# A change to a kernel

A Trainium2 kernel in raw Bass. Each change is traced through the code before it is run; then its result is given, and at the end why.

## The inputs

From the reference program:

~~~python
D_MODEL = 1024
BATCH = 1
SEQ = 256
DEPTH = 2
N_MIXERS = 2
N_CONV_LAYERS = (DEPTH + 1) // 2
N_LRU_LAYERS = DEPTH // 2
CONF_KERNEL = 31
D_RNN = D_MODEL
LRU_HEADS = 4
LRU_HEAD_DIM = D_RNN // LRU_HEADS
LRU_CONV = 4
LRU_C = 8.0
N_GROUPS = 4
EXPERTS_PER_GROUP = 8
N_EXPERTS = N_GROUPS * EXPERTS_PER_GROUP
TOP_K = 2
D_EXPERT = 512
ROW_BLOCK = 256
EPS = 1e-6
kernel_name = "hybrid_conformer_rglru_hmoe_adaln"
~~~

The reference program's inputs, by name, type and shape:

~~~text
x: float32 [1, 256, 1024]
c: float32 [1, 1024]
ada_w: float32 [2, 1024, 6144]
ada_b: float32 [2, 6144]
norm1_g: float32 [2, 1024]
norm2_g: float32 [2, 1024]
cm_w1: float32 [1, 1024, 2048]
cm_b1: float32 [1, 2048]
cm_dw: float32 [1, 31, 1024]
cm_dwb: float32 [1, 1024]
cm_ln_g: float32 [1, 1024]
cm_ln_b: float32 [1, 1024]
cm_w2: float32 [1, 1024, 1024]
cm_b2: float32 [1, 1024]
rg_wy: float32 [1, 1024, 1024]
rg_by: float32 [1, 1024]
rg_wx: float32 [1, 1024, 1024]
rg_bx: float32 [1, 1024]
rg_cw: float32 [1, 4, 1024]
rg_cb: float32 [1, 1024]
rg_wa: float32 [1, 4, 256, 256]
rg_ba: float32 [1, 4, 256]
rg_wi: float32 [1, 4, 256, 256]
rg_bi: float32 [1, 4, 256]
rg_lambda: float32 [1, 1024]
rg_wo: float32 [1, 1024, 1024]
rg_bo: float32 [1, 1024]
moe_wg: float32 [2, 1024, 4]
moe_bg: float32 [2, 4]
moe_wr: float32 [2, 1024, 32]
moe_br: float32 [2, 32]
moe_w_gate: float32 [2, 32, 1024, 512]
moe_w_up: float32 [2, 32, 1024, 512]
moe_w_down: float32 [2, 32, 512, 1024]
fin_ada_w: float32 [1024, 2048]
fin_ada_b: float32 [2048]
fin_g: float32 [1024]
~~~

## The kernel

This version passes the check below. Parts that the changes do not touch are left out, as marked.

~~~python
from contextlib import ExitStack
import concourse.bass as bass
from concourse import mybir
F32 = mybir.dt.float32
I32 = mybir.dt.int32
ALU = mybir.AluOpType
ACT = mybir.ActivationFunctionType
AX = mybir.AxisListType
P = 128
T = 256
TT = T // P
D = 1024
DC = D // P
EPS = 1e-6
TAPS = 31
LTAPS = 4
HEADS = 4
NG, NE = 4, 32
# ... lines 19 to 21 left out
SLOTS = 64
NSUB = P // SLOTS
MAXB = NE + (2 * T - NE) // SLOTS
MAXP = -(-MAXB // NSUB)
BIG = 1e30
GELU_A, GELU_B = 0.044715, 1.5957691216057308
PAR_A = {"n1": 0, "n2": 16, "fin": 32, "b1": 40, "dwb": 56, "lng": 64, "lnb": 72, "b2": 80, "c": 88}
PAR_B = {"by": 128, "bx": 136, "cb": 144, "ba": 152, "bi": 160, "lam": 168, "bo": 176, "cw": 184}
PAR_ADA = 256
# ... lines 31 to 33 left out
def dw_col(k, c):
    r = k * DC + c
    return PAR_DW + (r if r < DW_ROWS else P + r - DW_ROWS)
class Link:
    def __init__(self, eng, sem, base=0):
        self.eng, self.sem, self.base, self.n = eng, sem, base, 0
# ... lines 40 to 43 left out
def trunk(nc, x, c, ada_w, ada_b, norm1_g, norm2_g, cm_w1, cm_b1, cm_dw, cm_dwb, cm_ln_g, cm_ln_b,
# ... lines 45 to 48 left out
    with ctx:
        def sb(name, shape, dt=F32):
            return ctx.enter_context(nc.sbuf_tensor(name, shape, dt))
        def sem(name):
            return ctx.enter_context(nc.semaphore(name))
        ps = ctx.enter_context(nc.psum_tensor("ps", [P, 8, 512], F32))
        wbuf = sb("wbuf", [P, 24 * 1024])
        adabuf = sb("adabuf", [P, 2, 4, D])
        wab = sb("wab", [P, 2, HEADS, 2, 256])
        X = sb("X", [P, DC, T])
        H = sb("H", [P, DC, T])
        B = sb("B", [P, DC, T])
        C = sb("C", [P, DC, T])
# ... lines 62 to 68 stand in the diff
        brow = sb("brow", [1, 2, NG + NE])
        cb32 = sb("cb32", [P, DC, 32])
        rs = sb("rs", [P, T])
        gs = sb("gs", [P, DC])
        small = sb("small", [P, 8, DC])
        ident = sb("ident", [P, P])
        onesd = sb("onesd", [P, P])
        ones = sb("ones", [P, P])
        upper = sb("upper", [P, P])
        sel = sb("sel", [P, 1])
# ... lines 79 to 81 left out
        blk = sb("blk", [P, 2 * MAXP])
# ... lines 83 to 86 left out
        cnt = sb("cnt", [P, 4, NE])
        cmp3 = C[:, 0:5, :].rearrange("p c t -> p (c t)").rearrange("p (b e) -> p b e", e=NE)
# ... lines 89 to 96 stand in the diff
                              for i in range(3))
        scat = sg[:, 0, :]
        w1 = wbuf[:, 0:16384].rearrange("p (k n) -> p k n", k=DC)
        w2 = wbuf[:, 16384:24576].rearrange("p (k n) -> p k n", k=DC)
        rgw = [wbuf[:, i * 8192:(i + 1) * 8192].rearrange("p (k n) -> p k n", k=DC) for i in range(3)]
        vconf = V[:, :].rearrange("p (c t) -> p c t", c=DC)
# ... lines 103 to 110 left out
        xin = wbuf[:, 0:TT * D].rearrange("p (a d) -> p a d", a=TT)
# ... lines 112 to 114 left out
        s_x = sem("s_x")
# ... lines 116 to 118 left out
        s_wx, s_wy, s_wo, s_wab = sem("s_wx"), sem("s_wy"), sem("s_wo"), sem("s_wab")
# ... lines 120 to 124 left out
        dve_link = sem("dve_link")
        sel_ready = sem("sel_ready")
# ... lines 127 to 140 stand in the diff
        gb_ready = sem("gb_ready")
        mixer_read = sem("mixer_read")
        ux_mm, ux_ready, u_ready = sem("ux_mm"), sem("ux_ready"), sem("u_ready")
        q_mm, q_ready, g_in, g_sig, y_ready = sem("q_mm"), sem("q_ready"), sem("g_in"), sem("g_sig"), sem("y_ready")
        gate_mm, rg_ready, ta_ready, nk_in, nk_exp, nk_ln, nk_ready = (sem(n) for n in (
            "gate_mm", "rg_ready", "ta_ready", "nk_in", "nk_exp", "nk_ln", "nk_ready"))
        hs_ready = sem("hs_ready")
# ... lines 148 to 165 left out
        moe = [Moe(0), Moe(1)]
        def pcol(off, n=1):
            return par[:, off:off + n]
        def mcol(part, ch):
            return mod[:, part * DC + ch:part * DC + ch + 1]
# ... lines 171 to 174 left out
        def conv(g, link, ch, done):
            acc = B[:, ch, :]
            link(g.tensor_scalar(acc, vconf[:, ch, 0:T], pcol(dw_col(0, ch)), pcol(PAR_A["dwb"] + ch),
                                 ALU.mult, ALU.add))
            for k in range(1, TAPS):
                ins = g.scalar_tensor_tensor(out=acc, in0=vconf[:, ch, k:k + T], scalar=pcol(dw_col(k, ch)),
                                             in1=acc, op0=ALU.mult, op1=ALU.add)
                if k < TAPS - 1:
                    link(ins)
                else:
                    ins.then_inc(done, 1)
        block = ctx.enter_context(nc.Block())
        @block.sync
        def _(sp):
            def ada_load(part):
                src = ada_src(part).rearrange("(k p) n -> p k n", p=P)
                for h in range(2):
                    sp.wait_ge(ada_used, 2 * part + h + 1)
# ... lines 193 to 234 stand in the diff
                sp.dma_start(out[0, a * P:(a + 1) * P, :], htok[:, a, :]).then_inc(s_out, 16)
            sp.wait_ge(s_out, 16 * TT)
        @block.gpsimd
        def _(pool):
# ... lines 239 to 246 left out
            g.memset(onesd[:], 1.0 / D).then_inc(consts, 1)
            kw = dict(allow_small_or_imprecise_dtypes=True)
            g.iota(iota0[:], [[1, P]], base=0, channel_multiplier=0, **kw).then_inc(consts, 1)
            g.iota(iota1[:], [[1, P]], base=P, channel_multiplier=0, **kw).then_inc(consts, 1)
            g.iota(rev[:], [[-1, NE]], base=NE, channel_multiplier=0, **kw).then_inc(consts, 1)
# ... lines 252 to 257 stand in the diff
                link(g.tensor_tensor(sg[:, :, :], y, y, ALU.mult))
                link(g.tensor_scalar(sg[:, :, :], sg[:, :, :], GELU_A, 1.0, ALU.mult, ALU.add))
# ... lines 260 to 264 left out
        def _(act):
# ... lines 266 to 290 left out
                act.dma_start(wgr[:, l, :, NG:], moe_wr[l].rearrange("(k p) g -> p k g", p=P)).then_inc(s_router, 16)
            act.dma_start(brow[0:1, :, 0:NG], moe_bg.rearrange("(a l) g -> a l g", a=1)).then_inc(s_router, 16)
# ... lines 293 to 313 stand in the diff
                for n in range(DC):
                    act.wait_ge(o_mm, (k * DC + n) // 2 + 1)
                    if n == 0:
# ... lines 317 to 325 stand in the diff
            act.wait_ge(nk_exp, 2)
            a.activation(small[:, 5, :], small[:, 4, :], ACT.Ln).then_inc(nk_ln, 1)
            for m in range(DC):
                act.wait_ge(glu_mm, m + 1)
                if m >= 2:
# ... lines 331 to 349 stand in the diff
                act.wait_ge(ge_in, 2 * l + 2)
                a.activation(r1[:, 7, :], r1[:, 5, :], ACT.Exp).then_inc(ge_ready, 1)
            def tokens(l):
                act.wait_ge(ht_mm, 2 * l + 2)
                a.activation(htok[:, 1, :], ps[:, 2:4, :].rearrange("p b n -> p (b n)"), ACT.Copy).then_inc(ht_act, 1)
            def experts(l):
                m = moe[l]
                act.wait_ge(route_ready, l + 1)
                passes = act.value_load(tab[0:1, 0:1], min_val=1, max_val=MAXP)
                act.wait_ge(m.gath, 1)
                a.activation(xg[:, 0:4, :], ps[:, 6, :].rearrange("p (k s) -> p k s", k=4), ACT.Copy).then_inc(m.xga, 1)
                act.wait_ge(m.dnd, 1)
                act.sem_inc(m.dna, 1)
                with act.Fori(0, passes) as i:
                    act.wait_ge(m.used[1], i + 2)
                    act.wait_ge(m.hid, i + 1)
                    a.activation(sigb, ps[:, 4, :], ACT.Sigmoid).then_inc(m.sig, 1)
                    act.wait_ge(m.gath, i + 2)
                    a.activation(xg[:, 0:4, :], ps[:, 6, :].rearrange("p (k s) -> p k s", k=4), ACT.Copy).then_inc(m.xga, 1)
                    act.wait_ge(m.ht_mm, i + 1)
                    a.activation(hidT, ps[:, 4, :].rearrange("p (c s) -> p c s", c=FC), ACT.Copy).then_inc(m.ht, 1)
                    act.wait_ge(m.used[5], i + 2)
# ... lines 372 to 389 stand in the diff
            for h in range(HEADS):
                act.wait_ge(gate_mm, h + 1)
                act.wait_ge(u_ready, DC)
                for j in range(2):
                    n = 2 * h + j
                    a.activation(Dd[:, n, :], ps[:, 2 * (h % 2), j * T:(j + 1) * T], ACT.Sigmoid,
                                 bias=pcol(PAR_B["ba"] + n)).then_inc(rg_ready, 1)
                    a.activation(vflat[:, n, :], ps[:, 2 * (h % 2) + 1, j * T:(j + 1) * T], ACT.Sigmoid,
                                 bias=pcol(PAR_B["bi"] + n)).then_inc(rg_ready, 1)
            act.wait_ge(nk_ready, 1)
            act.wait_ge(rg_ready, 4 * HEADS)
            for n in range(DC):
                a.activation(H[:, n, :], Dd[:, n, :], ACT.Tanh, scale=small[:, 2, n:n + 1]).then_inc(ta_ready, 1)
                act.wait_ge(ta_ready, 2 * n + 1)
                a.activation(Dd[:, n, :], Dd[:, n, :], ACT.Exp, scale=small[:, 2, n:n + 1]).then_inc(ta_ready, 1)
# ... lines 405 to 419 stand in the diff
        def _(dve):
            v = nc.vector
            link = Link(dve, dve_link)
            def bc(t):
# ... lines 424 to 429 stand in the diff
                v.tensor_copy(par[:, i * P:i * P + PAR_TILES[i]],
                              ps[:, 4 + n % 4, 0:PAR_TILES[i]]).then_inc(par_ready, 1)
            dve.wait_ge(csig, 1)
# ... lines 433 to 472 stand in the diff
            v.tensor_tensor(small[:, 2, :], lam, small[:, 4, :], ALU.max).then_inc(nk_in, 1)
            link(v.tensor_scalar(small[:, 6, :], small[:, 4, :], 0.0, None, ALU.max))
            dve.wait_ge(nk_exp, 1)
            v.tensor_scalar(small[:, 4, :], small[:, 3, :], 1.0, None, ALU.add).then_inc(nk_exp, 1)
# ... lines 477 to 488 left out
            for m in range(DC):
# ... lines 490 to 514 stand in the diff
            def route(l):
# ... lines 516 to 562 left out
                link(v.tensor_tensor(cnt[:, 3, :], cnt[:, 2, :], cnt[:, 1, :], ALU.subtract))
                link(v.tensor_tensor(cmp3[:, :, :], cnt[:, 2, :].rearrange("p (o e) -> p o e", o=1).to_broadcast([P, 2 * MAXP, NE]),
# ... lines 565 to 572 stand in the diff
                for a in range(TT):
                    link(v.scalar_tensor_tensor(out=r32[:, 5, a, :], in0=cnt[:, 3, :], scalar=float(SLOTS),
# ... lines 575 to 578 left out
            def experts(l):
# ... lines 580 to 602 left out
                with dve.Fori(0, passes) as i:
# ... lines 604 to 617 left out
                    dve.wait_ge(m.used[3], i + 2)
# ... lines 619 to 622 left out
                    v.tensor_copy(scat[:, :], ps[:, 5, 0:T]).then_inc(m.sc, 1)
# ... lines 624 to 645 stand in the diff
                link(v.tensor_scalar(acc, vlru[:, n, 0:T], pcol(PAR_B["cw"] + n), pcol(PAR_B["cb"] + n),
                                     ALU.mult, ALU.add))
                for k in range(1, LTAPS):
                    ins = v.scalar_tensor_tensor(out=acc, in0=vlru[:, n, k:k + T], scalar=pcol(PAR_B["cw"] + k * DC + n),
# ... lines 650 to 664 left out
            for h in range(HEADS):
                two = slice(2 * h, 2 * h + 2)
                t = H[:, two, :]
                dve.wait_ge(b_ready, h + 1)
                link(v.tensor_tensor(t, t, vflat[:, two, :], ALU.mult))
                link(v.tensor_tensor(t, t, C[:, two, :], ALU.mult))
# ... lines 671 to 684 stand in the diff
        def _(pe):
            mm = nc.tensor.matmul
# ... lines 687 to 692 stand in the diff
                if q == 4:
# ... lines 694 to 711 stand in the diff
                        for j in range(4):
                            last = mm(ps[32 * j:32 * j + 32, 6 + n, :], cb32[:, 4 * h + j, :],
# ... lines 714 to 769 stand in the diff
                           start=(k == 0), stop=False, **kw)
                    last = mm(ps[:, 5, a * (NG + NE):(a + 1) * (NG + NE)], ones[0:1, :], brow[0:1, l, :],
                              start=False, stop=True, **kw)
                last.then_inc(lg_mm, 1)
                for a in range(TT):
                    for ch in range(DC):
# ... lines 776 to 781 stand in the diff
                mm(ps[:, 5, P + NE:P + 2 * NE], ones[:], mask[:, 0, :], start=True, stop=False, **kw)
                mm(ps[:, 5, P + NE:P + 2 * NE], upper[:], mask[:, 1, :], start=False, stop=True, **kw)
                mm(ps[:, 5, P + 2 * NE:P + 3 * NE], ones[:], mask[:, 0, :], start=True, stop=False, **kw)
                mm(ps[:, 5, P + 2 * NE:P + 3 * NE], ones[:], mask[:, 1, :], start=False, stop=True, **kw).then_inc(rank_mm, 1)
            def experts(l):
# ... lines 787 to 798 left out
                def scatter():
                    for ch in range(DC):
# ... lines 801 to 806 stand in the diff
                    mm(ps[:, b, :], scat[:, 0:P], htok[:, 0, 0:512], start=True, stop=False, **kw)
                pe.wait_ge(route_ready, l + 1)
                passes = pe.value_load(tab[0:1, 0:1], min_val=1, max_val=MAXP)
                with pe.Fori(0, passes) as i:
                    pe.wait_ge(m.xga, i + 1)
                    pe.wait_ge(m.xgd, i + 1)
                    pe.wait_ge(m.sc, i + 1)
# ... lines 814 to 820 stand in the diff
                                last = mm(ps[SLOTS * j:SLOTS * (j + 1), bank, :],
                                          xg[:, 4 * h + k, SLOTS * j:SLOTS * (j + 1)], wbuf[:, o:o + F],
                                          start=(h == 0 and k == 0), stop=(h == 1 and k == 3), **kw)
                        last.then_inc(m.used[ph], 1)
# ... lines 825 to 837 left out
                    pe.wait_ge(m.xga, i + 2)
# ... lines 839 to 845 stand in the diff
                                    o = ((4 + h) * NSUB + j) * 2048 + k * D + n * 512
# ... lines 847 to 849 left out
                        last.then_inc(m.used[4 + h], 1)
                pe.wait_ge(m.sc, passes + 1)
                pe.wait_ge(m.dna, passes + 1)
                pe.wait_ge(m.dnd, passes + 1)
                scatter().then_inc(m.y, 1)
            route(0)
            experts(0)
# ... lines 857 to 871 stand in the diff
                if h < 2:
# ... lines 873 to 875 left out
                for w in range(2):
                    for j in range(2):
                        for k in range(2):
# ... lines 879 to 905 stand in the diff
        "moe_w_up", "moe_w_down", "fin_ada_w", "fin_ada_b", "fin_g"]
def kernel(**inputs):
    import numpy as _np
# ... lines 909 to 915 stand in the diff
        arrays[f"in_{name}"] = a
# ... lines 917 to 921 left out
~~~

## The check

Each version is built for the chip and then run in the instruction-level simulator with its race detector on. The run must end, and the outputs must be finite and agree with the reference within bounds. A version can fail by a data race, a semaphore race, a deadlock, NaN or inf, wrong values, a read of memory that it has not written, or a refusal by the build. The simulator fills memory that was never written with NaN and refuses most reads of bytes that still belong to an earlier tile.

## Change 1, to the kernel above

~~~diff
--- before.py
+++ after.py
@@ -62,7 +62,9 @@
         Dd = sb("Dd", [P, DC, T])
         V = sb("V", [P, DC * (T + TAPS - 1)])
         sg = sb("sg", [P, 2, T])
-        rowsum = wab[:, 0, 0:2, :, :].rearrange("p h i j -> p (h i j)")
+        rowsum = sb("rowsum", [P, D])
+        modraw = sb("modraw", [P, 14 * DC])
+        diag = sb("diag", [P, NDIAG, P])
         par = sb("par", [P, 5 * P])
         mod = sb("mod", [P, 14 * DC])
         wgr = sb("wgr", [P, 2, DC, NG + NE])
@@ -89,8 +91,8 @@
         dflat = Dd[:, :, :].rearrange("p c t -> p (c t)")
         r32 = dflat[:, 0:6 * TT * NE].rearrange("p (i a e) -> p i a e", i=6, a=TT)
         dfree = 6 * TT * NE
-        tabf = sb("tabf", [P, 2 * MAXP + 1])
-        tab = sb("tab", [1, 2 * MAXP + 4], I32)
+        tabf = sb("tabf", [P, 4 * MAXP])
+        tab = sb("tab", [1, 4 * MAXP + 2], I32)
         gslot = sb("gslot", [P, 2, TT])
         gw = sb("gw", [P, 2, TT])
         pick, gate1, gate2 = (dflat[:, dfree + i * TT * P:dfree + (i + 1) * TT * P].rearrange("p (a s) -> p a s", a=TT)
@@ -127,14 +129,15 @@
         par_mm, par_ready = sem("par_mm"), sem("par_ready")
         x_mm, x_ready = sem("x_mm"), sem("x_ready")
         csig, cact = sem("csig"), sem("cact")
-        rows_ready, cols_mm, mod_ready = sem("rows_ready"), sem("cols_mm"), sem("mod_ready")
+        rows_ready, cols_mm, cols_ready, mod_ready = sem("rows_ready"), sem("cols_mm"), sem("cols_ready"), sem("mod_ready")
         sq_ready, ms_mm, xn_ready, h_ready = sem("sq_ready"), sem("ms_mm"), sem("xn_ready"), sem("h_ready")
         gs_ready = sem("gs_ready")
         inv_ready, root_ready, ln_inv, ln_root = sem("inv_ready"), sem("root_ready"), sem("ln_inv"), sem("ln_root")
         b2_ready, b_ready = sem("b2_ready"), sem("b_ready")
         glu_mm, sg_ready, v_ready = sem("glu_mm"), sem("sg_ready"), sem("v_ready")
         pad_ready = sem("pad_ready")
-        conv_dve = sem("conv_dve")
+        conv_dve, conv_mm, conv_pe = sem("conv_dve"), sem("conv_mm"), sem("conv_pe")
+        diag_ready, diag_used = sem("diag_ready"), sem("diag_used")
         mean_mm, cen_ready, csq_ready, var_mm, z_ready = sem("mean_mm"), sem("cen_ready"), sem("csq_ready"), sem("var_mm"), sem("z_ready")
         zs_ready, act_in = sem("zs_ready"), sem("act_in")
         o_mm, o_ready = sem("o_mm"), sem("o_ready")
@@ -193,42 +196,73 @@
                     sp.dma_start(adabuf[:, h, :, :], src[:, 4 * h:4 * h + 4, :]).then_inc(ada_landed[h], 16)
             def rows(w):
                 return w.rearrange("(k p) n -> p k n", p=P)
+            def experts_src(l):
+                return [w[l].rearrange("e (p k) f -> (e p) (k f)", p=P) for w in (moe_w_gate, moe_w_up, moe_w_down)]
+            def guess(l, matrix):
+                for h in range(2):
+                    for j in range(NSUB):
+                        slot = (2 * matrix + h) * NSUB + j
+                        sp.dma_start(wbuf[:, slot * 2048:(slot + 1) * 2048],
+                                     experts_src(l)[matrix][j * P:(j + 1) * P, h * 2048:(h + 1) * 2048]
+                                     ).then_inc(moe[l].landed[slot], 16)
             sp.dma_start(xin, x[0].rearrange("(a p) d -> p a d", p=P)).then_inc(s_x, 16)
-            for part in range(2):
-                ada_load(part)
-            sp.wait_ge(x_mm, 1)
+            ada_load(0)
+            ada_load(1)
+            sp.wait_ge(x_mm, DC // 2)
             sp.dma_start(w1, rows(cm_w1[0])).then_inc(s_w1, 16)
+            ada_load(2)
             sp.dma_start(w2, rows(cm_w2[0])).then_inc(s_w2, 16)
-            for part in range(2, 8):
-                ada_load(part)
+            ada_load(3)
+            ada_load(4)
+            sp.wait_ge(glu_mm, DC)
+            guess(0, 0)
+            guess(0, 1)
+            ada_load(5)
+            ada_load(6)
+            ada_load(7)
+            sp.wait_ge(o_mm, DC // 2)
+            guess(0, 2)
             def experts(l):
                 m = moe[l]
-                gsrc = moe_w_gate[l].rearrange("e (p k) f -> (e p) (k f)", p=P)
-                usrc = moe_w_up[l].rearrange("e (p k) f -> (e p) (k f)", p=P)
-                dsrc = moe_w_down[l].rearrange("e (p k) d -> (e p) (k d)", p=P)
                 sp.wait_ge(route_ready, l + 1)
                 passes = sp.value_load(tab[0:1, 0:1], min_val=1, max_val=MAXP)
-                nblk = sp.value_load(tab[0:1, 1:2], min_val=1, max_val=MAXB)
                 with sp.Fori(0, passes) as i:
                     ids = [sp.value_load(tab[0:1, bass.ds(i * NSUB + j + 2, 1)], min_val=0, max_val=NE - 1)
                            for j in range(NSUB)]
+                    load = [sp.value_load(tab[0:1, bass.ds(i * NSUB + j + 2 + 2 * MAXP, 1)], min_val=0, max_val=1)
+                            for j in range(NSUB)]
+                    turn, landed = sp.snap(i + 1), sp.snap((i + 1) * 16)
                     for ph in range(6):
-                        src, h = (gsrc, usrc, dsrc)[ph // 2], ph % 2
-                        sp.wait_ge(m.used[ph], i + 1)
+                        src, h = experts_src(l)[ph // 2], ph % 2
+                        sp.wait_ge(m.used[ph], turn)
                         for j in range(NSUB):
                             slot = ph * NSUB + j
                             dst = wbuf[:, slot * 2048:(slot + 1) * 2048]
+                            sp.wait_ge(m.landed[slot], landed)
                             sp.dma_start(dst, src[bass.ds(ids[j] * P, P), h * 2048:(h + 1) * 2048],
-                                         cond=(i * NSUB + j < nblk)).then_inc(m.landed[slot], 16)
-            experts(0)
-            sp.wait_ge(moe[0].y, 1)
-            for w, s, i in ((rg_wx, s_wx, 0), (rg_wy, s_wy, 1), (rg_wo, s_wo, 2)):
+                                         cond=(load[j] > 0)).then_inc(m.landed[slot], 16)
+                return sp.snap(passes + 1)
+            all_used = experts(0)
+            for i, (w, s) in enumerate(((rg_wx, s_wx), (rg_wy, s_wy), (rg_wo, s_wo))):
+                sp.wait_ge(moe[0].used[2 * i], all_used)
+                sp.wait_ge(moe[0].used[2 * i + 1], all_used)
                 sp.dma_start(rgw[i], rows(w[0])).then_inc(s, 16)
-                if i == 1:
+                if i == 0:
                     for n, g in enumerate((rg_wa, rg_wi)):
                         sp.dma_start(wab[:, n, :, :, :], g[0].rearrange("h (i p) j -> p h i j", p=P)).then_inc(s_wab, 16)
-            for part in range(8, 14):
-                ada_load(part)
+                if i == 1:
+                    ada_load(8)
+            ada_load(9)
+            sp.wait_ge(ux_mm, DC // 2)
+            guess(1, 0)
+            ada_load(10)
+            sp.wait_ge(q_mm, DC // 2)
+            guess(1, 1)
+            ada_load(11)
+            ada_load(12)
+            ada_load(13)
+            sp.wait_ge(o_mm, DC)
+            guess(1, 2)
             experts(1)
             for a in range(TT):
                 sp.wait_ge((ht_dve, ht_act)[a], 3)
@@ -252,6 +286,11 @@
             g.iota(blk[:], [[1, 2 * MAXP]], base=0, channel_multiplier=0, **kw).then_inc(consts, 1)
             g.iota(thr[:], [[SLOTS, T // SLOTS]], base=0, channel_multiplier=0, **kw).then_inc(consts, 1)
             g.memset(vconf[:, :, 0:TAPS - 1], 0.0).then_inc(pad_ready, 1)
+            pool.wait_ge(par_ready, 5)
+            for n, (ch, k) in enumerate((ch, k) for ch in PE_CHUNKS for k in range(TAPS)):
+                if n >= NDIAG:
+                    pool.wait_ge(diag_used, n - NDIAG + 1)
+                g.tensor_scalar(diag[:, n % NDIAG, :], ident[:], pcol(dw_col(k, ch)), None, ALU.mult).then_inc(diag_ready, 1)
             for q in range(DC // 2):
                 y = B[:, 2 * q:2 * q + 2, :]
                 pool.wait_ge(q_ready, 2 * q + 2)
@@ -293,21 +332,21 @@
             act.dma_start(brow[0:1, :, NG:], moe_br.rearrange("(a l) g -> a l g", a=1)).then_inc(s_router, 16)
             act.wait_ge(par_ready, 1)
             a.activation(small[:, 0, :], pcol(PAR_A["c"], DC), ACT.Sigmoid).then_inc(csig, 1)
-            def ada_rows(part):
+            def ada(part):
                 act.wait_ge(ada_used, 2 * part + 4)
-                if part >= 1:
-                    act.wait_ge(cols_mm, part)
                 a.activation(rowsum[:, :], ps[:, 6:8, :].rearrange("p b n -> p (b n)"), ACT.Copy).then_inc(rows_ready, 1)
-            def norm(k, src, sh_part):
-                act.wait_ge(x_ready, k + 1)
-                if k == 0:
-                    act.wait_ge(x_ready, 1)
-                a.activation(H[:, :, :], X[:, :, :], ACT.Square).then_inc(sq_ready, 1)
+                act.wait_ge(cols_mm, part + 1)
+                a.activation(modraw[:, part * DC:(part + 1) * DC], ps[:, 6, 0:DC], ACT.Copy).then_inc(cols_ready, 1)
+            def norm_stats(k):
+                for ch in range(DC):
+                    act.wait_ge(x_ready, k * DC + ch + 1)
+                    a.activation(H[:, ch, :], X[:, ch, :], ACT.Square).then_inc(sq_ready, 1)
                 act.wait_ge(inv_ready, k + 1)
                 a.activation(rs[:, :], rs[:, :], ACT.Sqrt).then_inc(root_ready, 1)
-                act.wait_ge(xn_ready, k + 1)
+            def norm_out(k, sh_part):
                 act.wait_ge(gs_ready, k + 1)
                 for ch in range(DC):
+                    act.wait_ge(xn_ready, (k * DC + ch) // 2 + 1)
                     a.activation(H[:, ch, :], H[:, ch, :], ACT.Identity, bias=mcol(sh_part, ch),
                                  scale=gs[:, ch:ch + 1]).then_inc(h_ready, 1)
             def out_proj(k, g1_part):
@@ -317,9 +356,10 @@
                         act.wait_ge(gb_ready, k + 1)
                     a.activation(C[:, n, :], ps[:, n // 2, (n % 2) * T:(n % 2 + 1) * T], ACT.Identity,
                                  bias=small[:, 1, n:n + 1], scale=mcol(g1_part, n)).then_inc(o_ready, 1)
-            for part in range(2):
-                ada_rows(part)
-            norm(0, X, 0)
+            norm_stats(0)
+            ada(0)
+            ada(1)
+            norm_out(0, 0)
             act.wait_ge(par_ready, 5)
             act.wait_ge(nk_in, 1)
             a.activation(small[:, 3, :], small[:, 2, :], ACT.Exp, scale=-1.0).then_inc(nk_exp, 1)
@@ -331,19 +371,27 @@
                     act.wait_ge(v_ready, m - 1)
                 a.activation(sg[:, m % 2, :], ps[:, m % 4, T:2 * T], ACT.Sigmoid,
                              bias=pcol(PAR_A["b1"] + DC + m)).then_inc(sg_ready, 1)
-                for part in ADA_AFTER.get(m, ()):
-                    ada_rows(part)
-            act.wait_ge(cen_ready, 1)
-            a.activation(Dd[:, :, :], C[:, :, :], ACT.Square).then_inc(csq_ready, 1)
+                if m == 2:
+                    ada(2)
+            for n, ch in enumerate(PE_CHUNKS):
+                act.wait_ge(conv_mm, n + 1)
+                a.activation(B[:, ch, :], ps[:, 5, 0:T], ACT.Identity, bias=pcol(PAR_A["dwb"] + ch)).then_inc(conv_pe, 1)
+            ada(3)
+            ada(4)
+            for q in range(DC // 2):
+                act.wait_ge(cen_ready, q + 1)
+                a.activation(Dd[:, 2 * q:2 * q + 2, :], C[:, 2 * q:2 * q + 2, :], ACT.Square).then_inc(csq_ready, 1)
             act.wait_ge(ln_inv, 1)
             a.activation(rs[:, :], rs[:, :], ACT.Sqrt).then_inc(ln_root, 1)
-            act.wait_ge(z_ready, 1)
             for ch in range(DC):
+                act.wait_ge(z_ready, ch // 2 + 1)
                 a.activation(Dd[:, ch, :], C[:, ch, :], ACT.Sigmoid, bias=pcol(PAR_A["lnb"] + ch),
                              scale=pcol(PAR_A["lng"] + ch)).then_inc(zs_ready, 1)
+            ada(5)
             act.wait_ge(act_in, DC)
             out_proj(0, 2)
-            norm(1, X, 3)
+            norm_stats(1)
+            norm_out(1, 3)
             def route(l):
                 act.wait_ge(ge_in, 2 * l + 1)
                 a.activation(r4[:, 1, :, :], r4[:, 0, :, :], ACT.Exp).then_inc(ge_ready, 1)
@@ -372,18 +420,24 @@
                     a.activation(dn[:, 0:512], ps[:, 6, :], ACT.Copy).then_inc(m.dna, 1)
             tokens(0)
             route(0)
+            ada(6)
+            ada(7)
             experts(0)
-            norm(2, X, 6)
-            act.wait_ge(par_ready, 5)
+            norm_stats(2)
+            norm_out(2, 6)
             act.wait_ge(pad_ready, 2)
             for n in range(DC):
                 act.wait_ge(ux_mm, n // 2 + 1)
                 a.activation(vlru[:, n, LTAPS - 1:], ps[:, n // 2, (n % 2) * T:(n % 2 + 1) * T], ACT.Identity,
                              bias=pcol(PAR_B["bx"] + n)).then_inc(ux_ready, 1)
+                if n % 4 == 3:
+                    ada(8 + n // 4)
             for n in range(DC):
                 act.wait_ge(q_mm, n // 2 + 1)
                 a.activation(B[:, n, :], ps[:, n // 2, (n % 2) * T:(n % 2 + 1) * T], ACT.Identity,
                              bias=pcol(PAR_B["by"] + n)).then_inc(q_ready, 1)
+                if n == 3:
+                    ada(10)
             for q in range(DC // 2):
                 act.wait_ge(g_in, q + 1)
                 a.activation(sg[:, :, :], sg[:, :, :], ACT.Sigmoid, scale=GELU_B).then_inc(g_sig, 1)
@@ -405,15 +459,17 @@
             for h in range(HEADS):
                 act.wait_ge(b2_ready, h + 1)
                 a.activation(H[:, 2 * h:2 * h + 2, :], H[:, 2 * h:2 * h + 2, :], ACT.Sqrt).then_inc(b_ready, 1)
-            for part in range(8, 14):
-                ada_rows(part)
+            for part in range(11, 14):
+                ada(part)
             act.wait_ge(hs_ready, DC)
             out_proj(1, 8)
-            norm(3, X, 9)
+            norm_stats(3)
+            norm_out(3, 9)
             tokens(1)
             route(1)
             experts(1)
-            norm(4, X, 12)
+            norm_stats(4)
+            norm_out(4, 12)
             act.wait_ge(fin_mm, 2)
             a.activation(htok[:, 1, :], ps[:, 2:4, :].rearrange("p b n -> p (b n)"), ACT.Copy).then_inc(ht_act, 1)
         @block.vector
@@ -424,6 +480,9 @@
                 return t.rearrange("p (o t) -> p o t", o=1).to_broadcast([P, DC, T])
             dve.wait_ge(consts, 8)
             v.tensor_reduce(sel[:, :], ident[:, 0:P:32], AX.X, ALU.add).then_inc(sel_ready, 1)
+            for ch in range(DC):
+                dve.wait_ge(x_mm, ch // 2 + 1)
+                v.tensor_copy(X[:, ch, :], ps[:, ch // 2, (ch % 2) * T:(ch % 2 + 1) * T]).then_inc(x_ready, 1)
             order = (0, 2, 1, 3, 4)
             for n, i in enumerate(order):
                 dve.wait_ge(par_mm, n + 1)
@@ -433,40 +492,41 @@
             dve.wait_ge(par_ready, 1)
             link(v.tensor_tensor(small[:, 1, :], small[:, 0, :], pcol(PAR_A["c"], DC), ALU.mult))
             v.tensor_copy(cb32[:, :, :], small[:, 1, :].rearrange("p (c o) -> p c o", o=1).to_broadcast([P, DC, 32])).then_inc(cact, 1)
-            dve.wait_ge(x_mm, 1)
-            link(v.tensor_copy(X[:, 0:4, :].rearrange("p c t -> p (c t)"), ps[:, 0:2, :].rearrange("p b n -> p (b n)")))
-            v.tensor_copy(X[:, 4:8, :].rearrange("p c t -> p (c t)"), ps[:, 2:4, :].rearrange("p b n -> p (b n)")).then_inc(x_ready, 1)
-            def ada_cols(part):
-                dve.wait_ge(cols_mm, part + 1)
-                v.tensor_tensor(mod[:, part * DC:(part + 1) * DC], ps[:, 5, 0:DC],
-                                pcol(PAR_ADA + part * DC, DC), ALU.add).then_inc(mod_ready, 1)
-            def norm(k, gain, sc_part):
-                dve.wait_ge(mod_ready, sc_part + 1)
+            mods = [0]
+            def ada_bias(first, last):
+                dve.wait_ge(cols_ready, last + 1)
+                both = slice(first * DC, (last + 1) * DC)
+                v.tensor_tensor(mod[:, both], modraw[:, both], par[:, PAR_ADA + first * DC:PAR_ADA + (last + 1) * DC],
+                                ALU.add).then_inc(mod_ready, 1)
+                mods[0] += 1
+                dve.wait_ge(mod_ready, mods[0])
+            def norm_stats(k):
+                dve.wait_ge(ms_mm, k + 1)
+                link(v.tensor_scalar(rs[:, :], ps[:, 4, 0:T], EPS, None, ALU.add))
+                v.reciprocal(rs[:, :], rs[:, :]).then_inc(inv_ready, 1)
+            def norm_gain(k, gain, sc_part):
                 if k >= 1:
                     dve.wait_ge(h_ready, k * DC)
                 v.scalar_tensor_tensor(out=gs[:, :], in0=mod[:, sc_part * DC:(sc_part + 1) * DC], scalar=1.0,
                                        in1=pcol(gain, DC), op0=ALU.add, op1=ALU.mult).then_inc(gs_ready, 1)
-                dve.wait_ge(ms_mm, k + 1)
-                link(v.tensor_scalar(rs[:, :], ps[:, 4, 0:T], EPS, None, ALU.add))
-                v.reciprocal(rs[:, :], rs[:, :]).then_inc(inv_ready, 1)
+            def pairs(t):
+                return t.rearrange("p (o t) -> p o t", o=1).to_broadcast([P, 2, T])
+            def norm_out(k):
                 dve.wait_ge(root_ready, k + 1)
-                v.tensor_tensor(H[:, :, :], X[:, :, :], bc(rs[:, :]), ALU.mult).then_inc(xn_ready, 1)
+                dve.wait_ge(x_ready, (k + 1) * DC)
+                for q in range(DC // 2):
+                    two = slice(2 * q, 2 * q + 2)
+                    v.tensor_tensor(H[:, two, :], X[:, two, :], pairs(rs[:, :]), ALU.mult).then_inc(xn_ready, 1)
             def out_proj(k, bias, g1_part):
-                dve.wait_ge(mod_ready, g1_part + 1)
                 v.tensor_tensor(small[:, 1, :], mod[:, g1_part * DC:(g1_part + 1) * DC], pcol(bias, DC),
                                 ALU.mult).then_inc(gb_ready, 1)
                 for n in range(DC):
                     dve.wait_ge(o_ready, k * DC + n + 1)
-                    ins = v.tensor_tensor(X[:, n, :], X[:, n, :], C[:, n, :], ALU.add)
-                    if n < DC - 1:
-                        link(ins)
-                    else:
-                        ins.then_inc(x_ready, 1)
-                dve.wait_ge(x_ready, 2 * k + 2)
-            for part in range(2):
-                ada_cols(part)
-            dve.wait_ge(x_ready, 1)
-            norm(0, PAR_A["n1"], 1)
+                    v.tensor_tensor(X[:, n, :], X[:, n, :], C[:, n, :], ALU.add).then_inc(x_ready, 1)
+            norm_stats(0)
+            ada_bias(0, 1)
+            norm_gain(0, PAR_A["n1"], 1)
+            norm_out(0)
             dve.wait_ge(par_ready, 5)
             lam = pcol(PAR_B["lam"], DC)
             link(v.tensor_scalar(small[:, 4, :], lam, -1.0, None, ALU.mult))
@@ -490,25 +550,36 @@
                 dve.wait_ge(sg_ready, m + 1)
                 v.scalar_tensor_tensor(out=vconf[:, m, TAPS - 1:], in0=ps[:, m % 4, 0:T], scalar=pcol(PAR_A["b1"] + m),
                                        in1=sg[:, m % 2, :], op0=ALU.add, op1=ALU.mult).then_inc(v_ready, 1)
+                if m == DC - 2:
+                    continue
+                if m == DC - 1:
+                    dve.wait_ge(v_ready, m)
+                    conv(v, link, m - 1, conv_dve)
+                    continue
                 dve.wait_ge(v_ready, m + 1)
                 conv(v, link, m, conv_dve)
-                for part in ADA_AFTER.get(m, ()):
-                    ada_cols(part)
             dve.wait_ge(mean_mm, 1)
-            v.tensor_tensor(C[:, :, :], B[:, :, :], bc(ps[:, 4, 0:T]), ALU.subtract).then_inc(cen_ready, 1)
+            for q in range(DC // 2):
+                two = slice(2 * q, 2 * q + 2)
+                v.tensor_tensor(C[:, two, :], B[:, two, :], pairs(ps[:, 4, 0:T]), ALU.subtract).then_inc(cen_ready, 1)
             dve.wait_ge(var_mm, 1)
-            link(v.tensor_scalar(rs[:, :], ps[:, 4, T:2 * T], EPS, None, ALU.add))
+            link(v.tensor_scalar(rs[:, :], ps[:, 5, T:2 * T], EPS, None, ALU.add))
             v.reciprocal(rs[:, :], rs[:, :]).then_inc(ln_inv, 1)
             dve.wait_ge(ln_root, 1)
-            v.tensor_tensor(C[:, :, :], C[:, :, :], bc(rs[:, :]), ALU.mult).then_inc(z_ready, 1)
-            dve.wait_ge(z_ready, 1)
+            for q in range(DC // 2):
+                two = slice(2 * q, 2 * q + 2)
+                v.tensor_tensor(C[:, two, :], C[:, two, :], pairs(rs[:, :]), ALU.mult).then_inc(z_ready, 1)
             for ch in range(DC):
+                dve.wait_ge(z_ready, ch // 2 + 1)
                 link(v.tensor_scalar(H[:, ch, :], C[:, ch, :], pcol(PAR_A["lng"] + ch), pcol(PAR_A["lnb"] + ch),
                                      ALU.mult, ALU.add))
                 dve.wait_ge(zs_ready, ch + 1)
                 v.tensor_tensor(B[:, ch, :], H[:, ch, :], Dd[:, ch, :], ALU.mult).then_inc(act_in, 1)
+            ada_bias(2, 4)
             out_proj(0, PAR_A["b2"], 2)
-            norm(1, PAR_A["n2"], 4)
+            norm_stats(1)
+            norm_gain(1, PAR_A["n2"], 4)
+            norm_out(1)
             def tokens(l):
                 dve.wait_ge(ht_mm, 2 * l + 1)
                 v.tensor_copy(htok[:, 0, :], ps[:, 0:2, :].rearrange("p b n -> p (b n)")).then_inc(ht_dve, 1)
@@ -565,8 +636,11 @@
                                      blk[:, :].rearrange("p (b o) -> p b o", o=1).to_broadcast([P, 2 * MAXP, NE]), ALU.is_le))
                 link(v.tensor_reduce(tabf[:, 0:2 * MAXP], cmp3[:, :, :], AX.X, ALU.add))
                 link(v.tensor_scalar(tabf[:, 0:2 * MAXP], tabf[:, 0:2 * MAXP], float(NE - 1), None, ALU.min))
-                link(v.tensor_copy(tab[0:1, 2:2 + 2 * MAXP], tabf[0:1, 0:2 * MAXP]))
-                link(v.tensor_copy(tab[0:1, 1:2], cnt[0:1, 2, NE - 1:NE]))
+                load = tabf[:, 2 * MAXP:4 * MAXP]
+                link(v.tensor_scalar(load, blk[:, :], cnt[:, 2, NE - 1:NE], None, ALU.is_lt))
+                link(v.tensor_tensor(cnt[:, 0, 0:NSUB], tabf[:, 0:NSUB], blk[:, 0:NSUB], ALU.not_equal))
+                link(v.tensor_tensor(load[:, 0:NSUB], load[:, 0:NSUB], cnt[:, 0, 0:NSUB], ALU.mult))
+                link(v.tensor_copy(tab[0:1, 2:2 + 4 * MAXP], tabf[0:1, 0:4 * MAXP]))
                 link(v.tensor_scalar(tabf[:, 0:MAXP], blk[:, 0:2 * MAXP:2], cnt[:, 2, NE - 1:NE], None, ALU.is_lt))
                 link(v.tensor_reduce(tabf[:, MAXP:MAXP + 1], tabf[:, 0:MAXP], AX.X, ALU.add))
                 v.tensor_copy(tab[0:1, 0:1], tabf[0:1, MAXP:MAXP + 1]).then_inc(route_ready, 1)
@@ -624,22 +698,20 @@
                     dve.wait_ge(m.used[5], i + 2)
                     v.tensor_copy(dn[:, 512:1024], ps[:, 7, :]).then_inc(m.dnd, 1)
                     assert lk.n == EXPERT_LINKS, lk.n
+                ada_bias(*((5, 7), (11, 13))[l])
                 g2 = 6 * l + 5
-                dve.wait_ge(mod_ready, g2 + 1)
                 dve.wait_ge(m.y, 1)
                 for ch in range(DC):
-                    ins = v.scalar_tensor_tensor(out=X[:, ch, :], in0=ps[:, ch // 2, (ch % 2) * T:(ch % 2 + 1) * T],
-                                                 scalar=mcol(g2, ch), in1=X[:, ch, :], op0=ALU.mult, op1=ALU.add)
-                    if ch < DC - 1:
-                        link(ins)
-                    else:
-                        ins.then_inc(x_ready, 1)
-                dve.wait_ge(x_ready, 2 * l + 3)
+                    v.scalar_tensor_tensor(out=X[:, ch, :], in0=ps[:, ch // 2, (ch % 2) * T:(ch % 2 + 1) * T],
+                                           scalar=mcol(g2, ch), in1=X[:, ch, :], op0=ALU.mult,
+                                           op1=ALU.add).then_inc(x_ready, 1)
             tokens(0)
             route(0)
             experts(0)
             dve.memset(vlru[:, :, 0:LTAPS - 1], 0.0).then_inc(pad_ready, 1)
-            norm(2, PAR_A["n1"] + DC, 7)
+            norm_gain(2, PAR_A["n1"] + DC, 7)
+            norm_stats(2)
+            norm_out(2)
             for n in range(DC):
                 dve.wait_ge(ux_ready, n + 1)
                 acc = C[:, n, :]
@@ -671,14 +743,17 @@
                 for n in (2 * h, 2 * h + 1):
                     link(v.tensor_tensor_scan(vflat[:, n, :], Dd[:, n, :], H[:, n, :], 0.0, ALU.mult, ALU.add))
                     v.tensor_tensor(B[:, n, :], B[:, n, :], vflat[:, n, :], ALU.mult).then_inc(hs_ready, 1)
-            for part in range(8, 14):
-                ada_cols(part)
+            ada_bias(8, 10)
             out_proj(1, PAR_B["bo"], 8)
-            norm(3, PAR_A["n2"] + DC, 10)
+            norm_gain(3, PAR_A["n2"] + DC, 10)
+            norm_stats(3)
+            norm_out(3)
             tokens(1)
             route(1)
             experts(1)
-            norm(4, PAR_A["fin"], 13)
+            norm_gain(4, PAR_A["fin"], 13)
+            norm_stats(4)
+            norm_out(4)
             dve.wait_ge(fin_mm, 1)
             v.tensor_copy(htok[:, 0, :], ps[:, 0:2, :].rearrange("p b n -> p (b n)")).then_inc(ht_dve, 1)
         @block.tensor
@@ -687,6 +762,13 @@
             kw = dict(skip_group_check=True)
             pe.wait_ge(consts, 8)
             pe.sem_inc(ada_used, 2)
+            pe.wait_ge(s_x, 16)
+            for ch in range(DC):
+                for a in range(TT):
+                    last = mm(ps[:, ch // 2, (ch % 2) * T + a * P:(ch % 2) * T + (a + 1) * P],
+                              xin[:, a, ch * P:(ch + 1) * P], ident[:], start=True, stop=True, **kw)
+                if ch % 2:
+                    last.then_inc(x_mm, 1)
             for q, i in enumerate((0, 2, 1, 3, 4)):
                 n = PAR_TILES[i]
                 pe.wait_ge(s_par[i], 16 * PAR_DMAS[i])
@@ -694,18 +776,12 @@
                     pe.wait_ge(par_ready, 1)
                 mm(ps[:, 4 + q % 4, 0:n], ptile[i][0:n, :], ident[0:n, 0:n],
                    start=True, stop=True).then_inc(par_mm, 1)
-            pe.wait_ge(s_x, 16)
-            for ch in range(DC):
-                for a in range(TT):
-                    last = mm(ps[:, ch // 2, (ch % 2) * T + a * P:(ch % 2) * T + (a + 1) * P],
-                              xin[:, a, ch * P:(ch + 1) * P], ident[:], start=True, stop=True)
-            last.then_inc(x_mm, 1)
             def ada(part):
                 if part == 0:
                     pe.wait_ge(cact, 1)
                     pe.wait_ge(par_ready, 5)
                 else:
-                    pe.wait_ge(rows_ready, part)
+                    pe.wait_ge(cols_ready, part)
                 for h in range(2):
                     pe.wait_ge(ada_landed[h], 16 * (part + 1))
                     for n in range(2):
@@ -714,56 +790,71 @@
                                       adabuf[:, h, j, n * 512:(n + 1) * 512], start=(h == 0), stop=(h == 1), **kw)
                     last.then_inc(ada_used, 1)
                 pe.wait_ge(rows_ready, part + 1)
-                if part >= 1:
-                    pe.wait_ge(mod_ready, part)
                 if part == 0:
-                    pe.wait_ge(x_ready, 1)
                     pe.wait_ge(sel_ready, 1)
                 for ch in range(DC):
-                    last = mm(ps[:, 5, ch:ch + 1], rowsum[:, ch * P:(ch + 1) * P], sel[:, :], start=True, stop=True, **kw)
+                    last = mm(ps[:, 6, ch:ch + 1], rowsum[:, ch * P:(ch + 1) * P], sel[:, :], start=True, stop=True, **kw)
                 last.then_inc(cols_mm, 1)
             def norm(k):
-                pe.wait_ge(sq_ready, k + 1)
                 for ch in range(DC):
+                    pe.wait_ge(sq_ready, k * DC + ch + 1)
                     last = mm(ps[:, 4, 0:T], onesd[:], H[:, ch, :], start=(ch == 0), stop=(ch == DC - 1), **kw)
                 last.then_inc(ms_mm, 1)
-                pe.wait_ge(h_ready, DC * (k + 1))
-            def proj(bank, off, w, col, src):
+            def proj(bank, off, w, col, src, ready=None, base=0):
                 for k in range(DC):
+                    if ready is not None:
+                        pe.wait_ge(ready, base + k + 1)
                     last = mm(ps[:, bank, off:off + T], w[:, k, col:col + P], src[:, k, :],
                               start=(k == 0), stop=(k == DC - 1), **kw)
                 return last
+            pe.wait_ge(par_ready, 1)
+            pe.wait_ge(par_ready, 5)
+            norm(0)
             ada(0)
             ada(1)
-            norm(0)
             pe.wait_ge(s_w1, 16)
             pe.wait_ge(par_ready, 5)
             for m in range(DC):
                 if m >= 4:
                     pe.wait_ge(v_ready, m - 3)
-                proj(m % 4, 0, w1, m * P, H)
+                proj(m % 4, 0, w1, m * P, H, h_ready if m == 0 else None)
                 proj(m % 4, T, w1, D + m * P, H).then_inc(glu_mm, 1)
-                for part in ADA_AFTER.get(m, ()):
-                    ada(part)
-            pe.wait_ge(conv_dve, DC)
+                if m == 2:
+                    ada(2)
+            for n, ch in enumerate(PE_CHUNKS):
+                pe.wait_ge(v_ready, ch + 1)
+                if n:
+                    pe.wait_ge(conv_pe, n)
+                for k in range(TAPS):
+                    pe.wait_ge(diag_ready, n * TAPS + k + 1)
+                    last = mm(ps[:, 5, 0:T], diag[:, (n * TAPS + k) % NDIAG, :], vconf[:, ch, k:k + T],
+                              start=(k == 0), stop=(k == TAPS - 1), **kw)
+                    if k < TAPS - 1:
+                        last.then_inc(diag_used, 1)
+                last.then_inc(conv_mm, 1)
+            ada(3)
+            ada(4)
             for ch in range(DC):
+                pe.wait_ge(conv_dve, min(ch + 1, DC - len(PE_CHUNKS)))
+                if ch >= DC - len(PE_CHUNKS):
+                    pe.wait_ge(conv_pe, ch + 1 - DC + len(PE_CHUNKS))
                 last = mm(ps[:, 4, 0:T], onesd[:], B[:, ch, :], start=(ch == 0), stop=(ch == DC - 1), **kw)
             last.then_inc(mean_mm, 1)
-            pe.wait_ge(csq_ready, 1)
             for ch in range(DC):
-                last = mm(ps[:, 4, T:2 * T], onesd[:], Dd[:, ch, :], start=(ch == 0), stop=(ch == DC - 1), **kw)
+                pe.wait_ge(csq_ready, ch // 2 + 1)
+                last = mm(ps[:, 5, T:2 * T], onesd[:], Dd[:, ch, :], start=(ch == 0), stop=(ch == DC - 1), **kw)
             last.then_inc(var_mm, 1)
+            ada(5)
             pe.wait_ge(s_w2, 16)
-            pe.wait_ge(act_in, DC)
             for n in range(DC):
-                last = proj(n // 2, (n % 2) * T, w2, n * P, B)
+                last = proj(n // 2, (n % 2) * T, w2, n * P, B, act_in if n == 0 else None)
                 if n % 2:
                     last.then_inc(o_mm, 1)
             norm(1)
             def route(l):
                 pe.wait_ge(s_router, 16 * 6)
                 pe.wait_ge(o_ready, DC * (l + 1))
-                pe.wait_ge(mod_ready, 8 + 6 * l)
+                pe.wait_ge(h_ready, DC * (2 * l + 2))
                 for a in range(TT):
                     for k in range(DC):
                         mm(ps[:, 5, a * (NG + NE):(a + 1) * (NG + NE)], H[:, k, a * P:(a + 1) * P], wgr[:, l, k, :],
@@ -776,6 +867,9 @@
                         last = mm(ps[:, 2 * a + ch // 4, (ch % 4) * P:(ch % 4 + 1) * P], H[:, ch, a * P:(a + 1) * P],
                                   ident[:], start=True, stop=True, **kw)
                     last.then_inc(ht_mm, 1)
+                if l == 0:
+                    ada(6)
+                    ada(7)
                 pe.wait_ge(mask_ready, l + 1)
                 mask = r32[:, 4, :, :]
                 mm(ps[:, 5, P:P + NE], upper[:], mask[:, 0, :], start=True, stop=True, **kw)
@@ -801,6 +895,7 @@
                         last = mm(ps[:, ch // 2, (ch % 2) * T:(ch % 2 + 1) * T], dn[:, ch * P:(ch + 1) * P],
                                   scat[:, :], start=False, stop=False, **kw)
                     return last
+                pe.wait_ge(cols_ready, (8, 14)[l])
                 gather(1)
                 pe.wait_ge(m.sc, 1)
                 for b in range(4):
@@ -814,7 +909,7 @@
                     for ph in range(4):
                         bank, h = 4 + ph // 2, ph % 2
                         for j in range(NSUB):
-                            pe.wait_ge(m.landed[ph * NSUB + j], (i + 1) * 16)
+                            pe.wait_ge(m.landed[ph * NSUB + j], (i + 2) * 16)
                         for k in range(4):
                             for j in range(NSUB):
                                 o = (ph * NSUB + j) * 2048 + k * F
@@ -839,7 +934,7 @@
                     pe.wait_ge(m.xgd, i + 2)
                     for h in range(2):
                         for j in range(NSUB):
-                            pe.wait_ge(m.landed[(4 + h) * NSUB + j], (i + 1) * 16)
+                            pe.wait_ge(m.landed[(4 + h) * NSUB + j], (i + 2) * 16)
                         for k in range(2):
                             for n in range(2):
                                 for j in range(NSUB):
@@ -857,15 +952,19 @@
             norm(2)
             pe.wait_ge(s_wx, 16)
             for n in range(DC):
-                last = proj(n // 2, (n % 2) * T, rgw[0], n * P, H)
+                last = proj(n // 2, (n % 2) * T, rgw[0], n * P, H, h_ready if n == 0 else None, 2 * DC)
                 if n % 2:
                     last.then_inc(ux_mm, 1)
+                if n % 4 == 3:
+                    ada(8 + n // 4)
             pe.wait_ge(s_wy, 16)
             for n in range(DC):
                 pe.wait_ge(ux_ready, 2 * (n // 2) + 2)
                 last = proj(n // 2, (n % 2) * T, rgw[1], n * P, H)
                 if n % 2:
                     last.then_inc(q_mm, 1)
+                if n == 3:
+                    ada(10)
             pe.wait_ge(s_wab, 32)
             for h in range(HEADS):
                 pe.wait_ge(u_ready, 2 * h + 2)
@@ -879,27 +978,29 @@
                             last = mm(ps[:, 2 * (h % 2) + w, j * T:(j + 1) * T], wab[:, w, h, k, j * P:(j + 1) * P],
                                       C[:, 2 * h + k, :], start=(k == 0), stop=(k == 1), **kw)
                 last.then_inc(gate_mm, 1)
-            for part in range(8, 14):
+            for part in range(11, 14):
                 ada(part)
             pe.wait_ge(s_wo, 16)
-            pe.wait_ge(hs_ready, DC)
             pe.wait_ge(rg_ready, 4 * HEADS)
             for n in range(DC):
-                last = proj(n // 2, (n % 2) * T, rgw[2], n * P, B)
+                last = proj(n // 2, (n % 2) * T, rgw[2], n * P, B, hs_ready if n == 0 else None)
                 if n % 2:
                     last.then_inc(o_mm, 1)
             norm(3)
             route(1)
             experts(1)
             norm(4)
+            pe.wait_ge(h_ready, 5 * DC)
             for a in range(TT):
                 for ch in range(DC):
                     last = mm(ps[:, 2 * a + ch // 4, (ch % 4) * P:(ch % 4 + 1) * P], H[:, ch, a * P:(a + 1) * P],
                               ident[:], start=True, stop=True, **kw)
                 last.then_inc(fin_mm, 1)
-ADA_AFTER = {3: (2,), 5: (3,), 7: (4, 5, 6, 7)}
 PAR_DMAS = (9, 8, 2, 1, 1)
 EXPERT_LINKS = 9
+PE_CHUNKS = (7,)
+NDIAG = 4
+DMA_SCRATCH = 1024
 _INS = ["x", "c", "ada_w", "ada_b", "norm1_g", "norm2_g", "cm_w1", "cm_b1", "cm_dw", "cm_dwb", "cm_ln_g",
         "cm_ln_b", "cm_w2", "cm_b2", "rg_wy", "rg_by", "rg_wx", "rg_bx", "rg_cw", "rg_cb", "rg_wa", "rg_ba",
         "rg_wi", "rg_bi", "rg_lambda", "rg_wo", "rg_bo", "moe_wg", "moe_bg", "moe_wr", "moe_br", "moe_w_gate",
@@ -909,7 +1010,7 @@
     import concourse.bacc as _bacc
     from concourse import mybir as _mybir
     from concourse.bass_utils import run_bass_kernel_spmd as _run
-    nc = _bacc.Bacc("TRN2", target_bir_lowering=False, num_devices=1)
+    nc = _bacc.Bacc("TRN2", target_bir_lowering=False, num_devices=1, dynamic_dma_scratch_size=DMA_SCRATCH)
     arrays, args = {}, []
     for name in _INS:
         a = _np.ascontiguousarray(inputs[name])
~~~

### Trace

1. Hunks in order.
 - Buffers: `rowsum` leaves `wab`; `modraw`, `diag` are new; `tabf` 80 wide, `tab` 82 wide.
 - Semaphores: `cols_ready`, `conv_mm`, `conv_pe`, `diag_ready`, `diag_used`.
 - SP: guessed expert loads, new order of `ada_load`, conditional reloads, earlier `rgw` loads.
 - Pool: 31 diagonal tiles for chunk 7, ring of 4.
 - ACT: `ada` copies both rows and columns from banks 6 and 7; norms split in two; chunk 7 of the convolution leaves bank 5.
 - DVE: X copied first, `x_ready` per chunk, `ada_bias`, convolution of 7 chunks, load flags in `tab`.
 - PE: x before par, columns in bank 6, convolution in bank 5, variance in bank 5, `landed` targets raised by 16.
 - Build: scratch 1024.

2. Space. MAXB = 32 + 480//64 = 39, MAXP = 20. Printed tensors per partition: wbuf 98304, adabuf 32768, wab 16384, five 8192 tiles 40960, V 9152, sg 2048, rowsum 4096, modraw and mod 896, diag 2048, par 2560, wgr 2304, brow 288, cb32 and rs 2048, gs and small 288, four constant squares 2048, sel 4, blk 160, cnt 512, tabf 320, tab 328, gslot and gw 32. The sum is 217548. The Trainium skill's SBUF page gives 224 KiB active, 229376; less 1024 leaves 228352. The unprinted iota tensors are of the order of 1 KiB, so about 10 KiB remain. Whether Pool issues DMAs that need more scratch stands in left-out lines.

3. Start order on PE. x matmuls fill banks 0 to 3, `x_mm` once per finished bank; DVE waits `ch // 2 + 1`, so it never reads a bank still being written. Par tiles follow in banks 4,5,6,7,4. Does `norm(0)` in bank 4 meet a DVE read of par? `pe.wait_ge(par_ready, 5)` closes it.

4. Moving x ahead of par removes one implication: `x_mm` no longer proves the par tiles were read. Could `w1` overwrite them, if they lie in `wbuf`? SP issues `ada_load(1)` before `w1`; its h=0 wait is `ada_used >= 3`, from 2 by `sem_inc` plus one from `ada(0)`, and `ada(0)` itself waits `par_ready` 5. So `w1` follows the par reads anyway. The home of `ptile` is in left-out lines; H is now written earlier than before, and that one alias cannot be tested.

5. `ada` handshake. Part 0: PE writes banks 6 and 7, `ada_used` reaches 4; ACT waits 4, copies, `rows_ready` 1. PE then writes columns into bank 6, `cols_mm` 1; ACT copies to `modraw`, `cols_ready` 1. Part 1 on PE waits `cols_ready` 1. Part 13: `ada_used` 30, `cols_ready` 14. Is `rowsum` overwritten while PE reads it? ACT's next copy waits for `ada_used` from matmuls issued after the column matmuls, and matmuls complete in program order on PE. Safe.

6. Who adds the bias? `ada_bias(0,1)` waits `cols_ready` 2, (2,4) 5, (5,7) 8, (8,10) 11, (11,13) 14, each followed by a wait on its own `mod_ready`. Part 5 is first read in `experts(0)` after (5,7); parts 8 to 10 after (8,10); 12 and 13 in norm 4 after (11,13). All fourteen are covered.

7. Norm counts. `x_ready` reaches 8, 16, 24, 32, 40. ACT waits `k*DC+ch+1`; DVE waits `(k+1)*DC`. `xn_ready` gives 4 per norm, and `(k*DC+ch)//2+1` runs 1..4 for k=0 and 17..20 for k=4. PE lost `h_ready` in `norm`; it returns in `proj` for m==0 (1..8), `route` (16, 32), ux (base 16: 17..24) and the end (40). Squares overwrite H only after X was updated, which follows `act_in`, `m.y` or `hs_ready`.

8. Convolution. DVE runs chunks 0..5 in turn, writes v for 6 and 7, waits `v_ready` 7 at m=7 and runs chunk 6: `conv_dve` ends at 7. PE waits `min(ch+1, 7)`, and `conv_pe` 1 for ch=7. Diagonals: n=0..3 go free; n=4 waits `diag_used` 1, n=30 waits 27; PE gives 30. Tap k waits `diag_ready` k+1, up to 31. No starvation. Operands of the diagonals are SBUF only, legal on Pool; `par_ready` 5 covers both `ident` and the taps.

9. Could variance in bank 5 collide with ACT's bank 5 read? PE passed `conv_pe` 1 before the mean finished. DVE reads the mean from bank 4 in four steps while PE writes bank 5: different banks. Chunk 7 padding comes from Pool's memset; Pool raises `diag_ready` on instructions behind it, each core in FIFO order.

10. Layer norm pairs: `csq_ready` 1..4 against `ch // 2 + 1`; ACT overwrites `Dd` only after `z_ready`, hence after `var_mm`. Bank 5 columns T:2T are read by DVE before `route` writes bank 5, through `act_in` and `h_ready`.

11. Guesses. `guess(0,0)` and `(0,1)` fill slots 0..7, that is columns 0..16383, after `glu_mm` 8; `(0,2)` fills slots 8..11 after `o_mm` 4. Pass 0: SP waits `landed` 16, reload brings 32; PE waits `(0+2)*16` = 32. Pass i: SP 16(i+1), PE 16(i+2). A false condition must still count; the earlier unconditional PE waits required the same.

12. Flags. `load` is `blk < nblk`; for the first two it is multiplied by `tabf != blk`, so a slot is skipped only when its expert is j, the one guessed, or inactive. Both `load` and ids go to `tab` 2..81; SP reads ids at 2+2i+j and flags at 42+2i+j, at most 81. Each DVE step is linked before `tabf` is reused. `cnt[:, 0]` is overwritten after `cnt[:, 3]` is formed; the printed later reads use rows 2 and 3, and row 0 only for the new `not_equal` result.

13. `rgw[i]` covers slots 4i..4i+3, phases 2i and 2i+1; SP waits `passes + 1` on both. Layer 1 guesses follow `ux_mm` 4, `q_mm` 4, `o_mm` 8. Each region's last reader is finished.

14. Is there a waiting cycle? `ada_load(7)` blocks SP until `ada(6)` in `route(0)`; PE reaches it with w2 already loaded. PE in `ada(6)` waits for ACT, which finishes `route(0)` first and needs DVE's second `ge_in`. Whether that precedes `rank_mm` is unprinted. `ada(8)` is issued before rgw[2] and `ada(9)` before the `ux_mm` wait; PE meets them in the same order.

15. Banks 6 and 7 pass to `gather` after `pe.wait_ge(cols_ready, (8, 14)[l])`, which closes the read of bank 6 by ACT.

16. Nothing printed fails. The riskiest new access is the guess writing `wbuf` ahead of routing, closed by `sp.wait_ge(m.landed[slot], landed)` with PE's `(i + 2) * 16`. Residual doubt lies in hidden aliases, the small scratch and the `ge_in` order. The forecast is a pass.

Verdict before the run: it passes the check (chance of passing: 77 in 100).

### Result

The version passed the check.

## Why change 1 passed

A near version failed with a data race:

~~~text
PsumBankConflict: PSUM bank conflict (core 0): PE WRITE(ps) and the earlier DVE READ(ps) both use PSUM bank 4, partitions 0-31, and nothing orders them: the earlier instruction is DVE instruction #266 and engine PE is only synchronized with DVE instructions through #263.
Prior Instruction I-1662 : DVE TensorTensor out=[dt.float32@C_set+1536:[[2048, 128], [1, 512]]] in=[dt.float32@B_set+1536:[[2048, 128], [1, 512]], dt.float32@ps_set+2048:[[4096, 128], [0, 2], [1, 256]]] op=AluOpType.subtract  update:S[cen_ready]++1
[cut]
~~~

From that version to this one (the hunks that bear on the fault; one other is left out):

~~~diff
--- before.py
+++ after.py
@@ -563,5 +564,5 @@
                 v.tensor_tensor(C[:, two, :], B[:, two, :], pairs(ps[:, 4, 0:T]), ALU.subtract).then_inc(cen_ready, 1)
             dve.wait_ge(var_mm, 1)
-            link(v.tensor_scalar(rs[:, :], ps[:, 4, T:2 * T], EPS, None, ALU.add))
+            link(v.tensor_scalar(rs[:, :], ps[:, 5, T:2 * T], EPS, None, ALU.add))
             v.reciprocal(rs[:, :], rs[:, :]).then_inc(ln_inv, 1)
             dve.wait_ge(ln_root, 1)
@@ -842,5 +843,5 @@
             for ch in range(DC):
                 pe.wait_ge(csq_ready, ch // 2 + 1)
-                last = mm(ps[:, 4, T:2 * T], onesd[:], Dd[:, ch, :], start=(ch == 0), stop=(ch == DC - 1), **kw)
+                last = mm(ps[:, 5, T:2 * T], onesd[:], Dd[:, ch, :], start=(ch == 0), stop=(ch == DC - 1), **kw)
             last.then_inc(var_mm, 1)
             ada(5)
~~~

The easiest place to break was the split layer norm. DVE now subtracts the mean in four pieces, each reading `ps[:, 4, 0:T]` and raising `cen_ready`. ACT squares a pair after one count, and PE starts the variance after `csq_ready` 1, which orders only the first piece before it.

The near version put the variance at `ps[:, 4, T:2 * T]`: other columns, same bank. Its message shows exactly that. `C_set+1536` is chunk 6, the last pair, so DVE #266 is piece q=3, while PE is synchronized only through #263, piece q=0. The Trainium skill's PSUM page states the rule: two engines may not use one bank and 32-partition quadrant at once, even at disjoint columns.

Here `last = mm(ps[:, 5, T:2 * T]` and the DVE read of `ps[:, 5, T:2 * T]` move the variance to bank 5. That bank's earlier reader is ACT's chunk 7 copy, and `pe.wait_ge(conv_pe, ch + 1 - DC + len(PE_CHUNKS))` waits for it (value 1) before the mean finishes. In the kernel before the change, one whole subtract ended before `csq_ready`, and that protected bank 4.

The trace in hindsight. The forecast was right. Step 9 decided it: "DVE reads the mean from bank 4 in four steps while PE writes bank 5: different banks", together with `conv_pe` 1 for ACT's read. The byte sum 217548, `ada_used` 30, `diag_used` 27 and the last flag index 81 all recount. Steps 2, 4 and 14 left the scratch size, the home of `ptile` and the `ge_in` order open on left-out lines. The pass settles them for the build and the simulator only; a chip was not run.

To carry over. When one instruction that reads a PSUM bank is split into pieces signalled one by one, check whether the next matmul waits for the last piece or writes another bank; separate columns of the same bank do not help.
